# A change to a kernel

A Trainium2 kernel in Tile. Each change is traced through the code before it is run; then its result is given, and at the end why.

## The inputs

From the reference program:

~~~python
D_MODEL = 2048
BATCH = 1
SEQ = 512
DEPTH = 1
GRID_W = 64
CTX_LEN = 256
FOURIER_GROUPS = 4
FOURIER_GROUP_W = 128
FOURIER_W = FOURIER_GROUPS * FOURIER_GROUP_W
MLA_HEADS = 8
Q_RANK = 512
KV_RANK = 256
QK_NOPE = 128
QK_ROPE = 64
QK_HEAD = QK_NOPE + QK_ROPE
V_HEAD = 128
ROPE_THETA = 10000.0
AXIS_PAIRS = QK_ROPE // 4
Q_BLOCK = 128
CONV_W = 512
CONV_K = 3
N_BRANCH = 3
D_FF = ((8 * D_MODEL // 3 + 255) // 256) * 256
N_MOD = 6
RMS_EPS = 1e-6
OFF_F = 0
OFF_CQ = OFF_F + FOURIER_W
OFF_CKV = OFF_CQ + Q_RANK
OFF_KR = OFF_CKV + KV_RANK
OFF_CX = OFF_KR + QK_ROPE
OFF_CB = OFF_CX + CONV_W
OFF_CC = OFF_CB + CONV_W
OFF_G = OFF_CC + CONV_W
N_IN = OFF_G + N_BRANCH * D_MODEL
kernel_name = "hybrid_fourier_mla_shortconv_dit"
_first_inputs = setup_inputs
_narrow_inputs = setup_inputs
~~~

The reference program's inputs, by name, type and shape:

~~~text
x: float32 [1, 512, 2048]
c: float32 [1, 2048]
ctx: float32 [1, 256, 2048]
c_ctx: float32 [2048]
w_ada: float32 [1, 2048, 12288]
b_ada: float32 [1, 12288]
norm_mix: float32 [1, 2048]
norm_ffn: float32 [1, 2048]
w_in: float32 [1, 2048, 9024]
b_gate: float32 [1, 6144]
q_a_norm: float32 [1, 512]
kv_a_norm: float32 [1, 256]
w_uq: float32 [1, 512, 1536]
w_ukv: float32 [1, 256, 2048]
q_norm: float32 [1, 192]
k_norm: float32 [1, 192]
w_f_out: float32 [1, 512, 2048]
w_mla_out: float32 [1, 1024, 2048]
conv_w: float32 [1, 3, 512]
w_conv_out: float32 [1, 512, 2048]
w_out: float32 [1, 2048, 2048]
w_ffn_gate: float32 [1, 2048, 5632]
w_ffn_up: float32 [1, 2048, 5632]
w_ffn_down: float32 [1, 5632, 2048]
~~~

## The kernel

This version passes the check below. Parts that the changes do not touch are left out, as marked.

~~~python
import math
from contextlib import ExitStack
import concourse.bass as bass
import concourse.tile as tile
from concourse import mybir
from concourse.masks import make_identity
from concourse._compat import with_exitstack
F32 = mybir.dt.float32
F32R = mybir.dt.float32r
BF16 = mybir.dt.bfloat16
AF = mybir.ActivationFunctionType
ALU = mybir.AluOpType
AX = mybir.AxisListType
PS = bass.MemoryType.PSUM
DR = bass.MemoryType.DRAM
P = 128
T = 512
D = 2048
KT = D // P
NCTX = 256
DFF = 5632
H = 8
NOPE = 128
ROPE = 64
KEYS = T + NCTX
OFF_CQ, OFF_CKV, OFF_CX, OFF_CB, OFF_CC, OFF_G = 512, 1024, 1344, 1856, 2368, 2880
EPS = 1e-6
@with_exitstack
def hybrid_block(ctx: ExitStack, tc: tile.TileContext, I, out):
    nc = tc.nc
    mul, add, sub = ALU.mult, ALU.add, ALU.subtract
    w_ada, w_in = I["w_ada"][0], I["w_in"][0]
    w_uq, w_ukv = I["w_uq"][0], I["w_ukv"][0]
    const = ctx.enter_context(tc.tile_pool(name="const", bufs=1))
    tmp = ctx.enter_context(tc.tile_pool(name="tmp", bufs=3))
    small = ctx.enter_context(tc.tile_pool(name="small", bufs=2))
    ypool = ctx.enter_context(tc.tile_pool(name="ypool", bufs=8))
    dram = ctx.enter_context(tc.tile_pool(name="dram", bufs=1, space=DR))
    padr = ctx.enter_context(tc.tile_pool(name="padr", bufs=1, side="right"))
    for pool, n in ((const, 56), (padr, 56)):
        pad = pool.tile([P, n], F32, name="pad")
        nc.gpsimd.memset(pad, 0.0)
    def t2(name="t2"):
        return tmp.tile([P, 512], F32, tag="t2", name=name)
    def yt(name, dt):
        return ypool.tile([P, 2, 512], dt, tag="yt", name=name)
    def tk(t):
        return slice(t * P, (t + 1) * P)
    def split_load(src, a, n):
        raw = stage.tile([P, a, n], F32, tag="raw", name="raw")
        nc.sync.dma_start(raw, src)
        hi = stage.tile([P, a, n], F32R, tag="whi", name="whi")
        lo = stage.tile([P, a, n], F32R, tag="wlo", name="wlo")
        nc.scalar.copy(hi, raw)
        nc.vector.tensor_tensor(lo, raw, hi.bitcast(F32), op=sub)
        return hi, lo
    def wblk(w, k0, nk, c0, n):
        return split_load(w[k0 * P:(k0 + nk) * P, c0:c0 + n].rearrange("(k p) n -> p k n", p=P), nk, n)
    def mm3(ps, a, b, start, stop):
        nc.tensor.matmul(ps, a[0], b[0], start=start, stop=False)
        nc.tensor.matmul(ps, a[1], b[0], start=False, stop=False)
        nc.tensor.matmul(ps, a[0], b[1], start=False, stop=stop)
    def split_to(hi, lo, src):
        nc.scalar.copy(hi, src)
        nc.vector.tensor_tensor(lo, src, hi.bitcast(F32), op=sub)
    ident = const.tile([P, P], F32, name="ident")
    make_identity(nc, ident)
    ones = const.tile([P, P], F32, name="ones")
    nc.vector.memset(ones, 1.0)
    mhalf = const.tile([P, 8], F32, name="mhalf")
    nc.vector.memset(mhalf, -0.5)
    cols = const.tile([P, P], F32, name="cols")
    cols2 = const.tile([P, P], F32, name="cols2")
    C_C, C_CC, C_NM, C_NF, C_BG, C_QA, C_KVA, C_QN, C_KN = 0, 16, 32, 48, 64, 112, 116, 118, 119
    C2_BA, C2_CW = 0, 96
    def rsq(dst, v):
        nc.gpsimd.tensor_tensor(dst, v, mhalf[:, :v.shape[-1]], op=ALU.pow)
    silc = const.tile([P, 32], F32, name="silc")
    modc = const.tile([P, 4, 16], F32, name="modc")
    a2 = const.tile([P, 16], F32, name="a2")
    AL = const.tile([P, KT, 2], F32, name="AL")
    SH = const.tile([P, KT, 2], F32, name="SH")
    gqk = const.tile([P, 1], F32, name="gqk")
    st_q = const.tile([P, 4], F32, name="st_q")
    rcq = const.tile([P, 4], F32, name="rcq")
    rcq2 = const.tile([P, 4], F32, name="rcq2")
    st_kv = const.tile([P, 6], F32, name="st_kv")
    rkv = const.tile([P, 6], F32, name="rkv")
    rkv2 = const.tile([P, 6], F32, name="rkv2")
    krss = const.tile([P, 6], F32, name="krss")
    krot = const.tile([P, 6, ROPE], F32, name="krot")
    spx = [dram.tile([P, 2, 512], F32, name=f"spx{i}") for i in range(8)]
    spa = [dram.tile([P, 512], F32, name=f"spa{i}") for i in range(KT)]
    spg = [dram.tile([P, 512], F32, name=f"spg{i}") for i in range(KT)]
    spn = [[dram.tile([P, 2, 512], F32, name=f"spn{c}_{i}") for i in range(8)] for c in range(3)]
    spf = [dram.tile([P, 3, 256], F32, name=f"spf{i}") for i in range(DFF // 256)]
    spt = [dram.tile([P, 2, 4, 256], F32, name=f"spt{i}") for i in range(DFF // 256)]
    actx = ExitStack()
    actp = actx.enter_context(tc.tile_pool(name="act1", bufs=16, reuse_waits="tile"))
    stage = actx.enter_context(tc.tile_pool(name="stage1", bufs=3, reuse_waits="tile"))
    sx = ExitStack()
    spool = sx.enter_context(tc.tile_pool(name="spool", bufs=6, reuse_waits="tile"))
    rx = ExitStack()
    rawpool = rx.enter_context(tc.tile_pool(name="rawpool", bufs=5, side="right", reuse_waits="tile"))
    psx = ExitStack()
    psp = psx.enter_context(tc.tile_pool(name="ps0", bufs=5, space=PS, reuse_waits="tile"))
    def bank(tag, name, bufs):
        return psp.tile([P, 512], F32, tag=tag, name=name, bufs=bufs)
    def act(name, dt):
        return actp.tile([P, 2, 512], dt, tag="act", name=name)
    order = ExitStack()
    order.enter_context(tc.manual_schedule(engines={mybir.EngineType.SP}))
    xs = small.tile([P, 4, 2], F32, name="xs", bufs=1)
    xT = [yt(f"xT{i}", F32) for i in range(8)]
    def load_tok(src, nt, half, ss, poolf):
        r = []
        for t in range(nt):
            x = poolf()
            nc.sync.dma_start(x, src[t * P:(t + 1) * P, half * 1024:(half + 1) * 1024])
            r.append(x)
        tok_stats(r, half, ss)
        return r
    def tok_stats(r, half, ss):
        for t, x in enumerate(r):
            junk = tmp.tile([P, 1024], BF16, tag="junk", name="junk", bufs=1)
            nc.scalar.activation(junk, x, AF.Square, accum_out=ss[:, t, half:half + 1])
    xr_ = [load_tok(I["x"][0], 4, 0, xs, lambda: spool.tile([P, 1024], F32, tag="s", name="xtok")),
           load_tok(I["x"][0], 4, 1, xs, lambda: actp.tile([P, 1024], F32, tag="act", name="xtok"))]
    rows = t2("rows")
    rows2 = t2("rows2")
    def load_rows(dst, r0, ap, n):
        (nc.scalar if dst is rows else nc.gpsimd).dma_start(dst[r0:r0 + n, :P], ap)
# ... lines 133 to 143 left out
    def x_tr(half):
        r = xr_[half]
        for k in range(8):
            kt = half * 8 + k
            pt = bank("tp", "ptx", 2)
            for t in range(4):
                nc.tensor.transpose(pt[:, t * P:(t + 1) * P], r[t][:, k * P:(k + 1) * P], ident)
            if half == 0 or k % 2 == 0:
                nc.vector.tensor_copy(xT[kt // 2][:, kt % 2], pt)
            else:
                nc.scalar.copy(xT[kt // 2][:, kt % 2], pt)
# ... lines 155 to 163 left out
    cst = [actp.tile([P, 8, P], F32R, tag="act", name=f"cst{i}") for i in range(2)]
# ... lines 165 to 171 left out
    def bcast_rows(dst, rs, n):
        pt = bank("tp", "ptb", 2)
        for t in range(n):
            dg = small.tile([P, P], F32, tag="dg", name="dg", bufs=2)
            nc.vector.tensor_scalar(dg, ident, rs[:, t:t + 1], None, op0=mul)
            nc.tensor.matmul(pt[:, t * P:(t + 1) * P], ones, dg, start=True, stop=True)
        nc.vector.tensor_copy(dst, pt[:, :n * P])
    def row_rstd(ss, n, width):
        ms = small.tile([P, 8], F32, tag="ms", name="ms")
        nc.vector.tensor_tensor(ms[:, :n], ss[:, :, 0], ss[:, :, 1], op=add)
        nc.vector.tensor_scalar(ms[:, :n], ms[:, :n], 1.0 / width, EPS, op0=mul, op1=add)
        rs = small.tile([P, 8], F32, tag="rs", name="rs")
        rsq(rs[:, :n], ms[:, :n])
        return rs
    rbc = spool.tile([P, 512], F32, tag="rbc", name="rbc", bufs=1)
# ... lines 187 to 191 left out
    rbc_c = spool.tile([P, NCTX], F32, tag="rbcc", name="rbc_c", bufs=1)
    POOL_UNITS = (0, 2, 4)
    fps = [bank("ps", f"fps{t}", 5) for t in range(4)]
    fq = []
    def f_step(n=1):
        for _ in range(n):
            if fq:
                c, j, t, fw = fq.pop(0)
                mm3(fps[t], (hh[c][:, j, tk(t)], hl[c][:, j, tk(t)]), fw,
                    c == 0 and j == 0, c == 7 and j == 1)
    for c in range(8):
        gv = bank("gv", "gv", 1) if c % 2 else bank("ps", "gv", 5)
        late = []
        for k2 in range(8):
            if k2 % 2:
                raw = stage.tile([P, 2, 2, 256], F32, tag="raw", name="raws")
            else:
                raw = rawpool.tile([P, 2, 2, 256], F32, tag="raws", name="raws", bufs=4)
            for s in range(2):
                nc.sync.dma_start(raw[:, :, s], w_ada[k2 * 256:(k2 + 1) * 256, s * D + c * 256:s * D + (c + 1) * 256]
                                  .rearrange("(k p) n -> p k n", p=P))
            rf = raw.rearrange("p k s n -> p k (s n)")
            hi = stage.tile([P, 2, 512], F32R, tag="whi", name="whi")
            lo = stage.tile([P, 2, 512], F32R, tag="wlo", name="wlo")
            nc.scalar.copy(hi, rf)
            eng = nc.gpsimd if k2 in POOL_UNITS else nc.vector
            eng.tensor_tensor(lo, rf, hi.bitcast(F32), op=sub)
            for j in range(2):
                kt = 2 * k2 + j
                nc.tensor.matmul(gv, cst[kt // 8][:, kt % 8], hi[:, j], start=kt == 0, stop=False)
            late.append((k2, lo))
            f_step()
            if len(late) > 1 or k2 == 7:
                for u, lo in late:
                    for j in range(2):
                        kt = 2 * u + j
                        nc.tensor.matmul(gv, cst[kt // 8][:, kt % 8], lo[:, j], start=False, stop=kt == KT - 1)
                late = []
        g4 = t2("g4")
# ... lines 231 to 234 left out
        gs = small.tile([P, 4, 2, 2], F32, tag="gs", name="gs")
        nc.vector.tensor_copy(gs.rearrange("p a b c -> p (a b c)"), pt[:, :16])
        g2 = small.tile([P, 4, 2], F32, tag="g2", name="g2")
# ... lines 238 to 253 left out
        rawf = stage.tile([P, 2, 512], F32, tag="raw", name="rawf")
        nc.sync.dma_start(rawf, w_in[2 * c * P:2 * (c + 1) * P, 0:512].rearrange("(k p) n -> p k n", p=P))
        for j in range(2):
            fhi = rawpool.tile([P, 512], F32R, tag="fhi", name="fhi", bufs=3)
            flo = rawpool.tile([P, 512], F32R, tag="flo", name="flo", bufs=3)
            split_to(fhi, flo, rawf[:, j])
            fq += [(c, j, t, (fhi, flo)) for t in range(4)]
    f_step(8)
    Fh = [spool.tile([P, 2, 512], F32R, tag="s", name=f"Fh{i}") for i in range(2)]
    Fl = [spool.tile([P, 2, 512], F32R, tag="s", name=f"Fl{i}") for i in range(2)]
    for t in range(4):
        split_to(Fh[t // 2][:, t % 2], Fl[t // 2][:, t % 2], fps[t])
    def hk(kt, sl=slice(None)):
        return hh[kt // 2][:, kt % 2, sl], hl[kt // 2][:, kt % 2, sl]
    mod_steps = []
    mod_acc = [None]
    def mod_step(b, kt):
        raw = stage.tile([P, 1024], F32, tag="raw", name="raw")
        nc.sync.dma_start(raw, w_ada[kt * P:(kt + 1) * P, 2 * D + b * 1024:2 * D + (b + 1) * 1024])
        if kt == 0:
            mod_acc[0] = apool.tile([P, 1024], F32, tag="macc", name="macc", bufs=1)
            nc.vector.tensor_scalar(mod_acc[0], raw, silc[:, 0:1], None, op0=mul)
        else:
            nc.vector.scalar_tensor_tensor(mod_acc[0], raw, silc[:, kt:kt + 1], mod_acc[0], op0=mul, op1=add)
        if kt == KT - 1:
            acc = mod_acc[0]
            pt = bank("tp", "ptm", 2)
            hi = stage.tile([P, 2, 512], F32R, tag="whi", name="mhi")
            lo = stage.tile([P, 2, 512], F32R, tag="wlo", name="mlo")
            split_to(hi, lo, acc.rearrange("p (a n) -> p a n", a=2))
            for i in range(2):
                nc.tensor.matmul(pt, sel[:, i], hi[:, i], start=i == 0, stop=False)
                nc.tensor.matmul(pt, sel[:, i], lo[:, i], start=False, stop=i == 1)
            r2 = t2("r2")
            nc.vector.tensor_copy(r2[:2], pt[:2])
# ... lines 289 to 298 left out
    def mods(n=1):
        for _ in range(n):
            if mod_steps:
                mod_step(*mod_steps.pop(0))
    rx.close()
    cqx = ExitStack()
    cqp = cqx.enter_context(tc.tile_pool(name="cqp", bufs=4, side="right", reuse_waits="tile"))
    cqr = [spool.tile([P, 2, 512], F32, tag="s", name=f"cqr{i}") for i in range(2)]
    ctok = [[None, None], [None, None]]
    cqps = [bank("ps", f"cqp{t}", 5) for t in range(4)]
    for k2 in range(8):
        w = wblk(w_in, 2 * k2, 2, OFF_CQ, 512)
        nc.sync.dma_start(spx[k2], xT[k2])
        if 2 <= k2 < 6:
            i, t = (k2 - 2) // 2, k2 % 2
            ctok[i][t] = ypool.tile([P, 1024], F32, tag="yt", name="ctok")
            nc.sync.dma_start(ctok[i][t], I["ctx"][0][tk(t), i * 1024:(i + 1) * 1024])
        for j in range(2):
            kt = 2 * k2 + j
            for t in range(4):
                mm3(cqps[t], hk(kt, tk(t)), (w[0][:, j], w[1][:, j]), kt == 0, kt == KT - 1)
    for t in range(4):
        junk = tmp.tile([P, 1024], BF16, tag="junk", name="junk", bufs=1)
# ... lines 322 to 326 left out
    cqT = [[cqp.tile([P, 512], F32R, tag="cq3", name=f"cqT{j}{s}", bufs=8) for s in range(2)] for j in range(4)]
# ... lines 328 to 335 left out
    cs = small.tile([P, 2, 2], F32, name="cs", bufs=1)
# ... lines 337 to 339 left out
    for q in range(4):
        hch[q] = ypool.tile([P, 4, NCTX], F32R, tag="yt", name=f"hch{q}")
        hcl[q] = ypool.tile([P, 4, NCTX], F32R, tag="yt", name=f"hcl{q}")
# ... lines 343 to 357 left out
    for k2 in range(8):
        w = wblk(w_in, 2 * k2, 2, OFF_CKV, 320)
        for j in range(2):
            kt = 2 * k2 + j
            ww = (w[0][:, j], w[1][:, j])
            for t in range(6):
                lhs = hk(kt, tk(t)) if t < 4 else (hch[kt // 4][:, kt % 4, tk(t - 4)], hcl[kt // 4][:, kt % 4, tk(t - 4)])
                mm3(kvp[t][:, :320], lhs, ww, kt == 0, kt == KT - 1)
    kvr = [spool.tile([P, 3, 320], F32, tag="s", name=f"kvr{i}") for i in range(2)]
    for t in range(6):
        junk = tmp.tile([P, 1024], BF16, tag="junk", name="junk", bufs=1)
# ... lines 369 to 373 left out
    psp = psx.enter_context(tc.tile_pool(name="ps1", bufs=6, space=PS, reuse_waits="tile"))
    gx = ExitStack()
    gpool = gx.enter_context(tc.tile_pool(name="gpool", bufs=8, side="right", reuse_waits="tile"))
# ... lines 377 to 380 left out
    def rope_tables(pool, gain, name):
        cs = t2("rcs")[:, :256].rearrange("p (t s f) -> p t s f", t=4, s=2)
        nc.sync.dma_start(cs, I["rope"].rearrange("(t p) (s f) -> p t s f", p=P, s=2))
        gb = const.tile([P, ROPE], F32, name="gb" + name)
        nc.sync.dma_start(gb, gain[0, NOPE:].partition_broadcast(P))
        C = pool.tile([P, 4, ROPE], F32, tag="C" + name, name="C" + name, bufs=1)
        S = pool.tile([P, 4, ROPE], F32, tag="S" + name, name="S" + name, bufs=1)
# ... lines 388 to 392 left out
        nc.vector.tensor_tensor(S[:, :, 32:], cs[:, :, 1], g1, op=mul)
        return C, S, gb
    Ck, Sk, gk = rope_tables(gpool, I["k_norm"], "k")
    for t in range(6):
        kr = kvr[t // 3][:, t % 3, 256:320]
        if t < 4:
            a = small.tile([P, 2, ROPE], F32, tag="ra", name="ra")
            b = small.tile([P, 2, ROPE], F32, tag="rb", name="rb")
# ... lines 401 to 403 left out
            nc.vector.tensor_tensor(krot[:, t], a[:, 0], b[:, 0], op=add)
        else:
            nc.vector.tensor_tensor(krot[:, t], kr, gk, op=mul)
    ckvT = [[cqp.tile([P, KEYS], F32R, tag="cq2", name=f"ckvT{j}{s}", bufs=4) for s in range(2)] for j in range(2)]
# ... lines 408 to 417 left out
    TH = T // 2 + 2
    G = [ypool.tile([P, 2, 2, 272], F32R, tag="yt", name=f"G{g}")[:, :, :, :TH] for g in range(4)]
    for tr in range(2):
        gp = [bank("ps", f"gp{g}", 6) for g in range(4)]
        for u in range(2):
            w = split_load(I["dft_t"][tr, u * 256:(u + 1) * 256].rearrange("(k p) n -> p k n", p=P), 2, TH)
            for j in range(2):
                t = 2 * u + j
                for g in range(4):
                    gsl = tk(g)
                    mm3(gp[g][:, :TH], (Fh[u][:, j, gsl], Fl[u][:, j, gsl]), (w[0][:, j], w[1][:, j]), t == 0, t == 3)
        for g in range(4):
            split_to(G[g][:, 0, tr], G[g][:, 1, tr], gp[g][:, :TH])
    dc = split_load(I["dft_c"].rearrange("s p n -> p s n"), 2, P)
    fTh = [yt(f"fTh{i}", F32R) for i in range(2)]
    fTl = [yt(f"fTl{i}", F32R) for i in range(2)]
    for g in range(4):
        pa = bank("ps", "pa", 6)
        pb = bank("ps", "pb", 6)
        mm3(pa[:, :TH], (dc[0][:, 0], dc[1][:, 0]), (G[g][:, 0, 0], G[g][:, 1, 0]), True, True)
        mm3(pb[:, :TH], (dc[0][:, 1], dc[1][:, 1]), (G[g][:, 0, 1], G[g][:, 1, 1]), True, True)
        sa = t2("sa")
        f = t2("f")
        nc.scalar.copy(sa[:, :257], pa[:, :257])
        nc.vector.tensor_tensor(f[:, :257], sa[:, :257], pb[:, :257], op=sub)
        nc.vector.tensor_tensor(f[:, 257:512], sa[:, 255:0:-1], pb[:, 255:0:-1], op=add)
        split_to(fTh[g // 2][:, g % 2], fTl[g // 2][:, g % 2], f)
    gx.close()
    sx.close()
    kv0p = cqx.enter_context(tc.tile_pool(name="kv0p", bufs=2, side="right", reuse_waits="tile"))
    ax = ExitStack()
    apool = ax.enter_context(tc.tile_pool(name="apool", bufs=2, side="right", reuse_waits="tile"))
    sel = apool.tile([P, 2, P], F32R, tag="sel", bufs=1, name="sel")
# ... lines 451 to 453 left out
    def proj_pair(w, c0, nkt, rhs, name, side=0):
        pp = [bank("ps", name, 6) for _ in range(2)]
        for k0 in range(0, nkt, 4):
            ww = wblk(w, k0, 4, c0, 256)
            mods(side)
            for k in range(4):
                kt = k0 + k
                for n in range(2):
                    mm3(pp[n], (ww[0][:, k, tk(n)], ww[1][:, k, tk(n)]), rhs(kt), kt == 0, kt == nkt - 1)
        return pp
    vTh = [yt(f"vTh{i}", F32R) for i in range(2)]
    vTl = [yt(f"vTl{i}", F32R) for i in range(2)]
    for i in range(2):
        cc = proj_pair(w_in, OFF_CC + 256 * i, KT, hk, "pcc", 1)
        cx = proj_pair(w_in, OFF_CX + 256 * i, KT, hk, "pcx", 1)
        ys = []
        for n in range(2):
            ct = 2 * i + n
            wv = [cols2[:, C2_CW + 4 * k + ct:C2_CW + 4 * k + ct + 1] for k in range(3)]
            uu = apool.tile([P, 512], F32, tag="cu", name="cu", bufs=2)
            yy = apool.tile([P, 512], F32, tag="cy", name="cy", bufs=2)
# ... lines 475 to 481 left out
        for n in range(2):
            nc.vector.tensor_tensor(ys[n], ys[n], cb[n], op=mul)
            split_to(vTh[i][:, n], vTl[i][:, n], ys[n])
    def fk(kt):
        return fTh[kt // 2][:, kt % 2], fTl[kt // 2][:, kt % 2]
    def vk(kt):
        return vTh[kt // 2][:, kt % 2], vTl[kt // 2][:, kt % 2]
    def gate(b, j, n, pp):
        s = apool.tile([P, 512], F32, tag="sg", name="sg", bufs=4)
        nc.scalar.activation(s, pp, AF.Sigmoid, bias=cols[:, C_BG + b * 16 + 2 * j + n:C_BG + b * 16 + 2 * j + n + 1])
        return s
    for j in range(8):
        c0 = 256 * j
# ... lines 495 to 502 left out
        for n in range(2):
            nc.vector.tensor_tensor(s2[n], s2[n], yc[n], op=mul)
            nc.gpsimd.tensor_tensor(s0[n], s0[n], s2[n], op=add)
            nc.sync.dma_start(spa[2 * j + n], s0[n])
        g1 = proj_pair(w_in, OFF_G + D + c0, KT, hk, "pg1", 1)
        for n in range(2):
            s1 = gate(1, j, n, g1[n])
            nc.sync.dma_start(spg[2 * j + n], s1)
    mods(200)
    raw = stage.tile([P, 2, 512], F32, tag="raw", name="raw")
    nc.sync.dma_start(raw, w_ukv[:, :512].rearrange("(k p) n -> p k n", p=P))
    kv0 = [kv0p.tile([P, 2, 512], F32R, tag="kv0", name=f"kv0{s}", bufs=2) for s in range(2)]
    split_to(kv0[0], kv0[1], raw)
    ax.close()
    actx.close()
    psx.close()
    bx = ExitStack()
    bpool = bx.enter_context(tc.tile_pool(name="bpool", bufs=4, reuse_waits="tile"))
    stage = bx.enter_context(tc.tile_pool(name="stageb", bufs=2, reuse_waits="tile"))
    rpool = bx.enter_context(tc.tile_pool(name="rpool", bufs=2, side="right", reuse_waits="tile"))
    psx = ExitStack()
    psp = psx.enter_context(tc.tile_pool(name="ps2", bufs=2, space=PS, reuse_waits="tile"))
    Cq, Sq, _ = rope_tables(rpool, I["q_norm"], "q")
    heads, attn = {}, []
    def prep(hp):
        kT = [bpool.tile([P, 4, KEYS], F32R, tag="kT", name=f"kT{s}") for s in range(2)]
        vv = [[bpool.tile([P, 3, 2, P], F32R, tag="vh", name=f"vh{u}"),
               kv0p.tile([P, 3, 2, P], F32R, tag="kv0", name=f"vl{u}", bufs=2) if hp == H // 2 - 1
               else ypool.tile([P, 3, 2, P], F32R, tag="yt", name=f"vl{u}")] for u in range(2)]
        qT = [bpool.tile([P, 4 - 2 * s, 512], F32R, tag=f"qT{s}", name=f"qT{s}", bufs=2) for s in range(2)]
        sq = small.tile([P, 4, 2], F32, tag="sq", name="sq")
        qsc = small.tile([P, 4, 2], F32, tag="qsc", name="qsc")
        heads[hp] = (qT, kT, vv, qsc)
        W = {}
        def kv_mm(t):
            if t == 0:
                W["kv"] = kv0 if hp == 0 else wblk(w_ukv, 0, 2, hp * 512, 512)
            kvw = W["kv"]
            if hp == 0 and t % 2:
                ps = psp.tile([P, 2, 512], F32, tag="sc", name="kvps", bufs=2)[:, 0]
            else:
                ps = bank("mm", "kvps", 2)
            for kt in range(2):
                mm3(ps, (ckvT[kt][0][:, tk(t)], ckvT[kt][1][:, tk(t)]), (kvw[0][:, kt], kvw[1][:, kt]), kt == 0, kt == 1)
            p3 = ps.rearrange("p (h s d) -> p h s d", h=2, s=2)
            ss = small.tile([P, 2], F32, tag="kss", name="kss")
            junk = tmp.tile([P, 1024], BF16, tag="junk", name="junk", bufs=1)
# ... lines 550 to 552 left out
            rk = small.tile([P, 2], F32, tag="rk", name="rk")
# ... lines 554 to 557 left out
            kn = small.tile([P, 2], F32, tag="kn", name="kn")
            nc.gpsimd.tensor_scalar(kn, rk, rkv[:, t:t + 1], None, op0=mul)
            ks = t2("ks")
            for h in range(2):
                nc.scalar.activation(ks[:, tk(h)], p3[:, h, 0], AF.Copy, scale=kn[:, h:h + 1])
                nc.gpsimd.tensor_scalar(ks[:, 256 + P * h:256 + P * h + P].rearrange("p (u d) -> p u d", u=2),
                                        krot[:, t].unsqueeze(1).broadcast_to([P, 2, ROPE]), rk[:, h:h + 1], None, op0=mul)
            return ks
        def kv_tr(t, ks):
            pt = bank("tp", "ptk", 2)
            for i in range(4):
                nc.tensor.transpose(pt[:, tk(i)], ks[:, tk(i)], ident)
            pn = pt[:, :256].rearrange("p (a b) -> p a b", a=2)
            kh, kl = kT[0][:, :2, tk(t)], kT[1][:, :2, tk(t)]
            nc.scalar.activation(kh, pn, AF.Copy, scale=gqk)
            nc.vector.scalar_tensor_tensor(kl, pn, gqk, kh.bitcast(F32), op0=mul, op1=sub)
            split_to(kT[0][:, 2:, tk(t)], kT[1][:, 2:, tk(t)], pt[:, 256:].rearrange("p (a b) -> p a b", a=2))
        def q_mm(t):
            if t == 0:
                W["q"] = [wblk(w_uq, 2 * i, 2, hp * 384, 384) for i in range(2)]
            if hp == 0 and t % 2:
                ps = psp.tile([P, 2, 512], F32, tag="sc", name="qps", bufs=2)[:, 0]
            else:
                ps = bank("mm", "qps", 2)
            for kt in range(4):
                w = W["q"][kt // 2]
                mm3(ps[:, :384], (cqT[kt][0][:, tk(t)], cqT[kt][1][:, tk(t)]), (w[0][:, kt % 2], w[1][:, kt % 2]), kt == 0, kt == 3)
            p3 = ps[:, :384].rearrange("p (h d) -> p h d", h=2)
            junk = tmp.tile([P, 1024], BF16, tag="junk", name="junk", bufs=1)
# ... lines 587 to 590 left out
            ra = small.tile([P, 2, ROPE], F32, tag="ra", name="ra")
            rb = small.tile([P, 2, ROPE], F32, tag="rb", name="rb")
# ... lines 593 to 596 left out
            nc.vector.tensor_tensor(qs[:, 256:].rearrange("p (h u d) -> p h u d", h=2, u=2),
                                    ra.unsqueeze(2).broadcast_to([P, 2, 2, ROPE]),
                                    rb.unsqueeze(2).broadcast_to([P, 2, 2, ROPE]), op=add)
            return qs
        def q_tr(t, qs):
            pt = bank("tp", "ptq", 2)
# ... lines 603 to 615 left out
        for mmf, trf, n in ((kv_mm, kv_tr, 6), (q_mm, q_tr, 4)):
            for t in range(n):
# ... lines 618 to 620 left out
                prev = (trf, t, r)
                yield
        prev[0](*prev[1:])
        yield
    def scores(i):
        hp, h, qt = i // 8, i // 4 % 2, i % 4
        qT, kT, vv, qsc = heads[hp]
        sc = psp.tile([P, 2, 512], F32, tag="sc", name="sc", bufs=2)
        for half in range(2):
            ksl = slice(384 * half, 384 * half + 384)
            o = sc[:, half, :384]
            mm3(o, (qT[0][:, h, tk(qt)], qT[1][:, h, tk(qt)]), (kT[0][:, h, ksl], kT[1][:, h, ksl]), True, False)
            for s in range(2):
                nc.tensor.matmul(o, qT[0][:, 2 + h, tk(qt)], kT[s][:, 2 + h, ksl], start=False, stop=s == 1)
        s3 = sc[:, :, :384]
        mx = small.tile([P, 1], F32, tag="mx", name="mx")
        nc.vector.reduce_max(mx, s3, axis=AX.XY)
        nb = small.tile([P, 1], F32, tag="nb", name="nb")
        nc.vector.tensor_scalar(nb, mx, qsc[:, qt, h:h + 1], -1.0, op0=mul, op1=mul)
        pr = rpool.tile([P, 2, 384], F32, tag="pr", name="pr")
        sm = small.tile([P, 1], F32, tag="sm", name="sm")
        nc.scalar.activation(pr, s3, AF.Exp, bias=nb, scale=qsc[:, qt, h:h + 1], accum_out=sm)
        ri = small.tile([P, 1], F32, tag="ri", name="ri")
        nc.vector.reciprocal(ri, sm)
        nc.vector.tensor_scalar(pr, pr, ri, None, op0=mul)
        return pr
    def transp(i, pr, PT):
        for half in range(2):
            pt = bank("tp", "ptp", 2)
            for b in range(3):
                nc.tensor.transpose(pt[:, tk(b)], pr[:, half, tk(b)], ident)
            p3t = pt[:, :384].rearrange("p (a b) -> p a b", a=3)
            split_to(PT[half][0][:, :, tk(i % 2)], PT[half][1][:, :, tk(i % 2)], p3t)
    def weigh(i, PT):
        hp, h, qp = i // 8, i // 4 % 2, i % 4 // 2
        vv = heads[hp][2]
        if hp == len(attn):
            attn.append((yt(f"ath{hp}", F32R), yt(f"atl{hp}", F32R)))
        av = bank("mm", "avps", 2)
        for kt in range(6):
            v = vv[kt // 3]
            mm3(av[:, :256], (v[0][:, kt % 3, h], v[1][:, kt % 3, h]), (PT[kt // 3][0][:, kt % 3], PT[kt // 3][1][:, kt % 3]),
                kt == 0, kt == 5)
        o = slice(256 * qp, 256 * qp + 256)
        split_to(attn[hp][0][:, h, o], attn[hp][1][:, h, o], av[:, :256])
    for _ in prep(0):
        pass
    NI = 4 * H
# ... lines 669 to 671 left out
    for i in range(NI):
        if i % 8 == 0 and i // 8 + 1 < H // 2:
            nxt = prep(i // 8 + 1)
        if i % 2 == 0:
            PTs[i // 2] = [[rpool.tile([P, 3, 256], F32R, tag=f"PT{s}", name=f"PT{s}", bufs=3) for s in range(2)]
                           for _ in range(2)]
        if i + 1 < NI:
            prs[i + 1] = scores(i + 1)
        if i % 2 == 0 and i > 0:
            weigh(i - 1, PTs.pop(i // 2 - 1))
        transp(i, prs.pop(i), PTs[i // 2])
        next(nxt, None)
        if i % 8 in (1,3,5,6):
            next(nxt, None)
    weigh(NI - 1, PTs.pop(NI // 2 - 1))
    psx.close()
    bx.close()
    cqx.close()
    act2x = ExitStack()
    actp = act2x.enter_context(tc.tile_pool(name="act2", bufs=16, reuse_waits="tile"))
    stage = act2x.enter_context(tc.tile_pool(name="stage2", bufs=3, reuse_waits="tile"))
    ex = ExitStack()
    ep = ex.enter_context(tc.tile_pool(name="ep1", bufs=2, side="right", reuse_waits="tile"))
    psx = ExitStack()
    psp = psx.enter_context(tc.tile_pool(name="ps3", bufs=6, space=PS, reuse_waits="tile"))
    def ak(kt):
        return attn[kt // 2][0][:, kt % 2], attn[kt // 2][1][:, kt % 2]
    mh, ml = [], []
    for j in range(8):
# ... lines 701 to 703 left out
        for n in range(2):
            g = ep.tile([P, 512], F32, tag="lg", name="lg", bufs=4)
            a = ep.tile([P, 512], F32, tag="la", name="la", bufs=4)
            nc.sync.dma_start(g, spg[2 * j + n])
            nc.sync.dma_start(a, spa[2 * j + n])
            ld.append((g, a))
        ym = proj_pair(I["w_mla_out"][0], 256 * j, 8, ak, "pym")
        for n in range(2):
            g, a = ld[n]
            nc.vector.tensor_tensor(g, g, ym[n], op=mul)
            nc.gpsimd.tensor_tensor(a, a, g, op=add)
            split_to(mh[j][:, n], ml[j][:, n], a)
    def mk(kt):
        return mh[kt // 2][:, kt % 2], ml[kt // 2][:, kt % 2]
    ex.close()
    MS = (0, 3, 2, 5, 4, 6, 1)
    FO = (0, 2, 6, 4, 3, 1, 5)
    wg, wu, wd = I["w_ffn_gate"][0], I["w_ffn_up"][0], I["w_ffn_down"][0]
    NP = DFF // 256
    CH = ((0, 6), (6, 8), (14, 8))
    wx = ExitStack()
    wpool = wx.enter_context(tc.tile_pool(name="wforms", bufs=3, side="right", reuse_waits="tile"))
    raws, forms = {}, {}
    seq = [[("u" if w else "g", j, "h", (wg, wu)[w], 0, 8) for w in (0, 1)] for j in range(NP)]
    seq = [seq[0]] + [[b] for p in seq[1:-1] for b in p] + [seq[-1]]
    for q, (p0, n_p) in enumerate(CH):
        d = [(q, j, q, wd, 2 * p0, n_p) for j in range(8)]
        seq += [d[0:2]] + [[b] for b in d[2:6]] + ([d[6:8]] if q < 2 else [[b] for b in d[6:8]])
    G = []
    for bs in seq:
        G += [(b, c) for c in range(bs[0][5] // 2) for b in bs]
    def load_w(i):
        if i < len(G):
            (_, j, _, w, r0, _), c = G[i]
            r0 = (r0 + 4 * c) * P
            raws[i] = wpool.tile([P, 2, 4, P], F32, tag="raw", name="raw", bufs=2)
            nc.sync.dma_start(raws[i].rearrange("p u (b q) n -> p (u b) (q n)", b=2),
                              w[r0:r0 + 4 * P, 256 * j:256 * j + 256].rearrange("(k p) n -> p k n", p=P))
    def form_w(i):
        if i < len(G):
            r = raws.pop(i)
            f = wpool.tile([P, 2, 4, P], F32, tag="wsum", name="wsum", bufs=2)
            nc.gpsimd.tensor_tensor(f[:, :, 0:2], r[:, :, 1:3], r[:, :, 3:4].broadcast_to([P, 2, 2, P]), op=add)
            nc.gpsimd.tensor_tensor(f[:, :, 2], f[:, :, 0], r[:, :, 2], op=add)
            nc.gpsimd.tensor_tensor(f[:, :, 3], f[:, :, 2], r[:, :, 0], op=add)
            hi = wpool.tile([P, 2, 7, P], F32R, tag="fhi", name="whi")
            lo = wpool.tile([P, 2, 7, P], F32R, tag="flo", name="wlo")
            split_to(hi[:, :, 0:3], lo[:, :, 0:3], r[:, :, 0:3])
            split_to(hi[:, :, 3:7], lo[:, :, 3:7], f)
            forms[i] = (hi, lo)
    ex = ExitStack()
    ep = ex.enter_context(tc.tile_pool(name="ep2", bufs=2, side="right", reuse_waits="tile"))
    xa = [None] * 8
    sqa = ep.tile([P, 512], F32, tag="sqa", name="sqa", bufs=1)
    nc.vector.scalar_tensor_tensor(a2, modc[:, 2], 1.0, cols[:, C_NF:C_NF + 16], op0=add, op1=mul)
    pms = bank("tp", "pms", 2)
    def mk(kt):
        return mh[kt // 2][:, kt % 2], ml[kt // 2][:, kt % 2]
    def sumsq(s, start, stop):
        for t in range(4):
            nc.tensor.matmul(pms[:, t:t + 1], s[:, tk(t)], ones[:, :1], start=start and t == 0, stop=stop and t == 3)
    order = ExitStack()
    for j in range(8):
        xr = ep.tile([P, 2, 512], F32, tag="xr", name="xr", bufs=1)
        nc.sync.dma_start(xr, spx[j])
        if j == 7:
            sumsq(sqa, True, False)
        po = proj_pair(I["w_out"][0], 256 * j, KT, mk, "pwo")
        xn = ep.tile([P, 2, 512], F32, tag="xn", name="xn", bufs=1)
        xa[j] = yt(f"xa{j}", F32)
        if j == 7:
            order.enter_context(tc.manual_schedule())
            load_w(3)
            load_w(4)
        for n in range(2):
            kt = 2 * j + n
            nc.vector.scalar_tensor_tensor(xn[:, n], po[n], modc[:, 0, kt:kt + 1], xr[:, n], op0=mul, op1=add)
            if kt == 0:
                nc.scalar.activation(sqa, xn[:, n], AF.Square)
            else:
                s = t2("sq2")
                nc.scalar.activation(s, xn[:, n], AF.Square)
                if j < 7:
                    nc.gpsimd.tensor_tensor(sqa, sqa, s, op=add)
                else:
                    sumsq(s, False, n == 1)
        for n in range(2):
            nc.scalar.activation(xa[j][:, n], xn[:, n], AF.Copy, scale=a2[:, 2 * j + n:2 * j + n + 1])
        nc.sync.dma_start(spn[0][j], xn)
        if j in (3, 4, 5):
            load_w(j - 3)
            form_w(j - 3)
    ms = small.tile([P, 8], F32, tag="ms", name="ms")
    nc.vector.tensor_scalar(ms[:, :4], pms[:, :4], 1.0 / D, EPS, op0=mul, op1=add)
    rs = small.tile([P, 8], F32, tag="rs", name="rs")
    rsq(rs[:, :4], ms[:, :4])
    rb2 = bank("tp", "ptb", 2)
    for t in range(4):
        dg = ep.tile([P, P], F32, tag="dg2", name="dg2", bufs=4)
        nc.vector.tensor_scalar(dg, ident, rs[:, t:t + 1], None, op0=mul)
        nc.tensor.matmul(rb2[:, tk(t)], ones, dg, start=True, stop=True)
    rbs = tmp.tile([P, 512], F32, tag="junk", name="rbs", bufs=1)
    def norm(c, rb):
        h = xa[c]
        if c == 0:
            for j in range(2):
                nc.vector.tensor_tensor(h[:, j], h[:, j], rb, op=mul)
        else:
            nc.vector.tensor_tensor(h, h, rb.unsqueeze(1).broadcast_to([P, 2, 512]), op=mul)
        for j in range(2):
            nc.scalar.activation(h[:, j], h[:, j], AF.Identity, bias=modc[:, 1, 2 * c + j:2 * c + j + 1])
# ... lines 815 to 820 left out
    mpool = mx_.enter_context(tc.tile_pool(name="mpool", bufs=8, reuse_waits="tile"))
    psx = ExitStack()
    psp = psx.enter_context(tc.tile_pool(name="ps4", bufs=2, space=PS, reuse_waits="tile"))
    mv, arr = {}, {}
    def load_t(q, p):
        m = mv[q, p] = mpool.tile([P, 2, 7, 256], F32R, tag="mv", name=f"mv{p}")
        arr[q, p] = yt("araw", F32).rearrange("p a (b n) -> p (a b) n", b=2)
        nc.sync.dma_start(arr[q, p][:, 0:3], spf[CH[q][0] + p])
        nc.sync.dma_start(m[:, :, 3:7].bitcast(F32), spt[CH[q][0] + p])
    def split_t(q, p):
        m = mv[q, p]
        split_to(m[:, 0, 0:3], m[:, 1, 0:3], arr.pop((q, p))[:, 0:3])
    def sums(b):
        ta = t2("ta").rearrange("p (a n) -> p a n", a=2)
        tb = t2("tb").rearrange("p (a n) -> p a n", a=2)
        nc.gpsimd.tensor_tensor(ta, b[:, 3:4].broadcast_to([P, 2, 256]), b[:, 1:3], op=sub)
        return ta, tb
    def sums2(b, ta, tb):
        nc.vector.tensor_tensor(tb[:, 1], b[:, 1], ta[:, 1], op=sub)
        nc.vector.tensor_tensor(tb[:, 0], b[:, 0], tb[:, 1], op=sub)
    def split_sums(h, l, ta, tb):
        nc.scalar.copy(h[:, 1:3], ta)
        nc.scalar.copy(h[:, 0:4:3], tb)
        nc.vector.tensor_tensor(l[:, 1:3], ta, h[:, 1:3].bitcast(F32), op=sub)
        nc.vector.tensor_tensor(l[:, 0:4:3], tb, h[:, 0:4:3].bitcast(F32), op=sub)
    def form_h(p):
        b = xa[p].rearrange("p k (h t) -> p (k h) t", h=2)
        m = mv["h", p] = mpool.tile([P, 2, 7, 256], F32R, tag="mv", name=f"mv{p}")
        if p == 0:
            split_to(m[:, 0, 0:2], m[:, 1, 0:2], b[:, 0:2])
            split_to(m[:, 0, 2], m[:, 1, 2], b[:, 2])
            t = sums(b)
        else:
            t = sums(b)
            split_to(m[:, 0, 0:3], m[:, 1, 0:3], b[:, 0:3])
        if p < 6:
            norm(p + 2, rbs)
        sums2(b, *t)
        split_sums(m[:, 0, 3:7], m[:, 1, 3:7], *t)
    def products(sp, hi, lo, q, c, n_p):
        for u in range(2):
            m = mv[q, 2 * c + u]
            first, last = c + u == 0, 2 * c + u == n_p - 1
            for f in FO:
                o = sp[:, f]
                nc.tensor.matmul(o, hi[:, u, f], m[:, 0, MS[f]], start=first and f % 2 == 0, stop=False, skip_group_check=True)
                nc.tensor.matmul(o, lo[:, u, f], m[:, 0, MS[f]], start=False, stop=False, skip_group_check=True)
                nc.tensor.matmul(o, hi[:, u, f], m[:, 1, MS[f]], start=False, stop=last, skip_group_check=True)
    def recombine(sp, out):
        wk = yt("wk", F32).rearrange("p a (b n) -> p (a b) n", b=2)
        nc.scalar.copy(wk[:, 0], sp[:, 2])
        nc.vector.tensor_tensor(wk[:, 1], sp[:, 5], wk[:, 0], op=sub)
        nc.vector.tensor_tensor(wk[:, 2:4], sp[:, 3:5], wk[:, 1:2].broadcast_to([P, 2, 256]), op=add)
        nc.vector.tensor_tensor(out[:, 0], sp[:, 0], wk[:, 0], op=add)
        nc.vector.tensor_tensor(out[:, 1], sp[:, 6], wk[:, 2], op=sub)
        nc.vector.tensor_tensor(out[:, 2], sp[:, 1], wk[:, 3], op=add)
        nc.vector.tensor_tensor(out[:, 3], sp[:, 4], wk[:, 2], op=add)
    halves = {}
    def load_x(kind, j):
        xds[j] = yt("xd", F32)
        nc.sync.dma_start(xds[j], spn[kind][j])
    def close_block(kind, j, sp, wait):
        o = yt("fo", F32)
        ob = o.rearrange("p a (b n) -> p (a b) n", b=2)
        recombine(sp, ob)
        if kind == "g":
            yield
            nc.scalar.activation(ob, ob, AF.Silu)
            halves[j] = ob
        elif kind == "u":
            yield
            g = halves.pop(j)
            nc.gpsimd.tensor_tensor(g, g, ob, op=mul)
            nc.sync.dma_start(spf[j], g[:, 0:3])
            yield
            t = sums(g)
            sums2(g, *t)
            yield
            h, l = [yt(n, F32R).rearrange("p a (b n) -> p (a b) n", b=2) for n in ("th", "tl")]
            split_sums(h, l, *t)
            nc.sync.dma_start(spt[j][:, 0], h.bitcast(F32))
            nc.sync.dma_start(spt[j][:, 1], l.bitcast(F32))
        else:
            xd = xds.pop(j)
            if wait:
                for n in range(2):
                    kt = 2 * j + n
                    nc.vector.scalar_tensor_tensor(xd[:, n], o[:, n], modc[:, 3, kt:kt + 1], xd[:, n], op0=mul, op1=add)
                if kind < 2:
                    nc.sync.dma_start(spn[kind + 1][j], xd)
                    return
                for _ in range(wait):
                    yield
            pt = (sp if wait else psp.tile([P, 8, 256], F32, tag="sp", name="pto"))[:, 0:4]
            ot = yt("ot", F32).rearrange("p a (b n) -> p (a b) n", b=2)
            for n in range(2):
                if not wait:
                    kt = 2 * j + n
                    nc.vector.scalar_tensor_tensor(xd[:, n], o[:, n], modc[:, 3, kt:kt + 1], xd[:, n], op0=mul, op1=add)
                for t in range(4):
                    nc.tensor.transpose(pt[:, t, n * P:(n + 1) * P], xd[:, n, tk(t)], ident)
            nc.scalar.copy(ot[:, 0:2], pt[:, 0:2])
            if wait:
                nc.scalar.copy(ot[:, 2:4], pt[:, 2:4])
            else:
                nc.vector.tensor_copy(ot[:, 2:4], pt[:, 2:4])
            nc.sync.dma_start(out[:, 256 * j:256 * j + 256].rearrange("(t p) d -> p t d", p=P), ot)
    beside, xds = {}, {}
    def at(i, *w):
        beside.setdefault(i, []).append(w)
    for p in range(2, 8):
        at(p - 2, form_h, p)
    for q in range(3):
        i0 = next(i for i, (b, c) in enumerate(G) if b[0] == q)
        n0 = (-6, -5, -4, -2, -1, 1, 2, 4) if q != 1 else (-8, -7, -4, -3, -2, 0, 1, 3)
        for p in range(CH[q][1]):
            at(i0 + n0[p], load_t, q, p)
            at(i0 + n0[p] + 1, split_t, q, p)
    norm(1, rbs)
    form_h(0)
    form_h(1)
    sps, closing = {}, []
    for i, (b, c) in enumerate(G):
        for x in list(closing):
            if next(x, 0) == 0:
                closing.remove(x)
        if i:
            load_w(i + 4)
            form_w(i + 2)
        for w in beside.pop(i, ()):
            w[0](*w[1:])
        if c == 0:
            sps[b[:2]] = psp.tile([P, 8, 256], F32, tag="sp", name="pf" + {"g": "g", "u": "u"}.get(b[0], "d"))
        last = c == b[5] // 2 - 1
        if last and b[0] not in ("g", "u"):
            load_x(b[0], b[1])
        products(sps[b[:2]], *forms.pop(i), b[2], c, b[5])
        if last:
            closing.append(close_block(b[0], b[1], sps.pop(b[:2]), 0 if i == len(G) - 1 else 1 if b[1] == 0 else 2))
    for x in closing:
        for _ in x:
            pass
    order.close()
    psx.close()
    mx_.close()
    wx.close()
_INS = ["x", "c", "ctx", "c_ctx", "w_ada", "b_ada", "norm_mix", "norm_ffn", "w_in", "b_gate", "q_a_norm", "kv_a_norm",
        "w_uq", "w_ukv", "q_norm", "k_norm", "w_f_out", "w_mla_out", "conv_w", "w_conv_out", "w_out",
        "w_ffn_gate", "w_ffn_up", "w_ffn_down"]
def _tables():
    import numpy as np
    t = np.arange(T)
    inv = (np.float32(10000.0) ** (-np.arange(16, dtype=np.float32) / np.float32(16))).astype(np.float32)
    ang = np.concatenate([(t // 64)[:, None].astype(np.float32) * inv, (t % 64)[:, None].astype(np.float32) * inv], axis=1)
    rope = np.concatenate([np.cos(ang), np.sin(ang)], axis=1).astype(np.float32)
    a = 2 * np.pi * ((t[:, None] * np.arange(T // 2 + 2)[None]) % T) / T
    dft_t = np.stack([np.cos(a), np.sin(a)]).astype(np.float32)
    n = np.arange(P)
    b = 2 * np.pi * ((n[:, None] * n[None]) % P) / P
    dft_c = (np.stack([np.cos(b), np.sin(b)]) / math.sqrt(T * P)).astype(np.float32)
    return {"rope": rope, "dft_t": dft_t, "dft_c": dft_c}
def kernel(**inputs):
    import numpy as _np
    import concourse.bacc as _bacc
    import concourse.tile as _tile
    from concourse import mybir as _mybir
    from concourse.bass_utils import run_bass_kernel_spmd as _run
    nc = _bacc.Bacc("TRN2", target_bir_lowering=False, num_devices=1, dynamic_dma_scratch_size=2048)
    arrays, aps = {}, {}
    given = {n: inputs[n] for n in _INS}
    given.update(_tables())
    for name, v in given.items():
        a = _np.ascontiguousarray(v)
        arrays[f"in_{name}_dram"] = a
        aps[name] = nc.dram_tensor(f"in_{name}_dram", a.shape, _mybir.dt.from_np(a.dtype), kind="ExternalInput").ap()
    o = nc.dram_tensor("out_0_dram", (T, D), _mybir.dt.from_np(_np.dtype("float32")), kind="ExternalOutput").ap()
    with _tile.TileContext(nc, schedule_with_timeline_sim=True) as tc:
        hybrid_block(tc, aps, o)
    r = _run(nc, [arrays], core_ids=[0])
    return r.results[0]["out_0_dram"].reshape(1, T, D)
~~~

## The check

Each version is built for the chip and then run in the instruction-level simulator with its race detector on. The run must end, and the outputs must be finite and agree with the reference within bounds. A version can fail by a data race, a semaphore race, a deadlock, NaN or inf, wrong values, a read of memory that it has not written, or a refusal by the build. The simulator fills memory that was never written with NaN and refuses most reads of bytes that still belong to an earlier tile. Tile gives a tile its slot at its first write; tiles of one tag take their slots in the order in which the code first writes them, while other ready work may be reordered; a deadlock over slots is found when the kernel is built. The race detector takes semaphore waits and drains, with what follows from them, as order. Queue order serves between TensorE's matmuls and transposes, except in the row-tile case below; on another engine it does not order a compute instruction's write after an earlier compute instruction's read, whatever the distance. It also counts as data races, when nothing orders them, two engines on one PSUM bank and 32-partition quadrant, reads included; two matmuls from different row tiles of one tiling mode into one bank and quadrant; and two Pool instructions in which different Q7 cores both read or both write the same 16 partitions, the cores being counted from each operand's start partition. A wait on an engine's compute instruction covers its earlier compute instructions. Most reads of SBUF or PSUM bytes last written under another tensor's name are refused, padding included.

## Change 1, to the kernel above

~~~diff
--- before.py
+++ after.py
@@ -732,6 +732,7 @@
     G = []
     for bs in seq:
         G += [(b, c) for c in range(bs[0][5] // 2) for b in bs]
+    PL = 8
     def load_w(i):
         if i < len(G):
             (_, j, _, w, r0, _), c = G[i]
@@ -742,15 +743,18 @@
     def form_w(i):
         if i < len(G):
             r = raws.pop(i)
+            hi = wpool.tile([P, 2, 7, P], F32R, tag="fhi", name="whi")
+            lo = wpool.tile([P, 2, 7, P], F32R, tag="flo", name="wlo")
+            forms[i] = (hi, lo)
+            if i < PL:
+                split_to(hi[:, :, 0:4], lo[:, :, 0:4], r)
+                return
             f = wpool.tile([P, 2, 4, P], F32, tag="wsum", name="wsum", bufs=2)
             nc.gpsimd.tensor_tensor(f[:, :, 0:2], r[:, :, 1:3], r[:, :, 3:4].broadcast_to([P, 2, 2, P]), op=add)
             nc.gpsimd.tensor_tensor(f[:, :, 2], f[:, :, 0], r[:, :, 2], op=add)
             nc.gpsimd.tensor_tensor(f[:, :, 3], f[:, :, 2], r[:, :, 0], op=add)
-            hi = wpool.tile([P, 2, 7, P], F32R, tag="fhi", name="whi")
-            lo = wpool.tile([P, 2, 7, P], F32R, tag="flo", name="wlo")
             split_to(hi[:, :, 0:3], lo[:, :, 0:3], r[:, :, 0:3])
             split_to(hi[:, :, 3:7], lo[:, :, 3:7], f)
-            forms[i] = (hi, lo)
     ex = ExitStack()
     ep = ex.enter_context(tc.tile_pool(name="ep2", bufs=2, side="right", reuse_waits="tile"))
     xa = [None] * 8
@@ -847,16 +851,27 @@
         b = xa[p].rearrange("p k (h t) -> p (k h) t", h=2)
         m = mv["h", p] = mpool.tile([P, 2, 7, 256], F32R, tag="mv", name=f"mv{p}")
         if p == 0:
-            split_to(m[:, 0, 0:2], m[:, 1, 0:2], b[:, 0:2])
-            split_to(m[:, 0, 2], m[:, 1, 2], b[:, 2])
-            t = sums(b)
+            for j in range(2):
+                split_to(m[:, 0, 2 * j:2 * j + 2], m[:, 1, 2 * j:2 * j + 2], b[:, 2 * j:2 * j + 2])
         else:
-            t = sums(b)
-            split_to(m[:, 0, 0:3], m[:, 1, 0:3], b[:, 0:3])
+            split_to(m[:, 0, 0:4], m[:, 1, 0:4], b)
         if p < 6:
             norm(p + 2, rbs)
+    def form_hs(p):
+        b = xa[p].rearrange("p k (h t) -> p (k h) t", h=2)
+        m = mv["h", p]
+        t = sums(b)
         sums2(b, *t)
         split_sums(m[:, 0, 3:7], m[:, 1, 3:7], *t)
+    def plain(sp, hi, lo, c):
+        for u in range(2):
+            m = mv["h", 2 * c + u]
+            for k in range(2):
+                for n in range(2):
+                    q = 2 * k + n
+                    mm3(sp[:, 2 * n:2 * n + 2].rearrange("p a n -> p (a n)"), (hi[:, u, q], lo[:, u, q]),
+                        [m[:, x, 2 * k:2 * k + 2].rearrange("p a n -> p (a n)") for x in range(2)],
+                        c + u + k == 0, c == 3 and u + k == 2)
     def products(sp, hi, lo, q, c, n_p):
         for u in range(2):
             m = mv[q, 2 * c + u]
@@ -879,9 +894,28 @@
     def load_x(kind, j):
         xds[j] = yt("xd", F32)
         nc.sync.dma_start(xds[j], spn[kind][j])
+    def spill(j, g):
+        nc.sync.dma_start(spf[j], g[:, 0:3])
+        yield
+        t = sums(g)
+        sums2(g, *t)
+        yield
+        h, l = [yt(n, F32R).rearrange("p a (b n) -> p (a b) n", b=2) for n in ("th", "tl")]
+        split_sums(h, l, *t)
+        nc.sync.dma_start(spt[j][:, 0], h.bitcast(F32))
+        nc.sync.dma_start(spt[j][:, 1], l.bitcast(F32))
     def close_block(kind, j, sp, wait):
+        if (kind, j) == ("u", 0):
+            g = halves.pop(j)
+            nc.vector.tensor_tensor(g, g, sp[:, 0:4], op=mul)
+            yield from spill(j, g)
+            return
         o = yt("fo", F32)
         ob = o.rearrange("p a (b n) -> p (a b) n", b=2)
+        if (kind, j) == ("g", 0):
+            nc.scalar.activation(ob, sp[:, 0:4], AF.Silu)
+            halves[j] = ob
+            return
         recombine(sp, ob)
         if kind == "g":
             yield
@@ -891,15 +925,7 @@
             yield
             g = halves.pop(j)
             nc.gpsimd.tensor_tensor(g, g, ob, op=mul)
-            nc.sync.dma_start(spf[j], g[:, 0:3])
-            yield
-            t = sums(g)
-            sums2(g, *t)
-            yield
-            h, l = [yt(n, F32R).rearrange("p a (b n) -> p (a b) n", b=2) for n in ("th", "tl")]
-            split_sums(h, l, *t)
-            nc.sync.dma_start(spt[j][:, 0], h.bitcast(F32))
-            nc.sync.dma_start(spt[j][:, 1], l.bitcast(F32))
+            yield from spill(j, g)
         else:
             xd = xds.pop(j)
             if wait:
@@ -930,6 +956,8 @@
         beside.setdefault(i, []).append(w)
     for p in range(2, 8):
         at(p - 2, form_h, p)
+    for p in range(8):
+        at(min(p + 2, 8), form_hs, p)
     for q in range(3):
         i0 = next(i for i, (b, c) in enumerate(G) if b[0] == q)
         n0 = (-6, -5, -4, -2, -1, 1, 2, 4) if q != 1 else (-8, -7, -4, -3, -2, 0, 1, 3)
@@ -954,7 +982,10 @@
         last = c == b[5] // 2 - 1
         if last and b[0] not in ("g", "u"):
             load_x(b[0], b[1])
-        products(sps[b[:2]], *forms.pop(i), b[2], c, b[5])
+        if i < PL:
+            plain(sps[b[:2]], *forms.pop(i), c)
+        else:
+            products(sps[b[:2]], *forms.pop(i), b[2], c, b[5])
         if last:
             closing.append(close_block(b[0], b[1], sps.pop(b[:2]), 0 if i == len(G) - 1 else 1 if b[1] == 0 else 2))
     for x in closing:
~~~

### Trace

1. The diff in order.
- `PL = 8` names the first eight weight groups.
- `form_w`: for `i < PL` it splits raw `r` into slots 0:4 of the `fhi`/`flo` tiles and returns without `wsum`. Otherwise the work is the same, with the tile() calls moved up.
- `form_h`: splits all four quarters of `xa[p]` into `m[:, x, 0:4]`. The sums move to the new `form_hs`, which writes `m[:, x, 3:7]`.
- `plain`: matmuls into `sp[:, 0:4]`, the first two banks of an `sp` tile.
- `spill` holds the former tail of "u". `close_block` gains branches for ("u",0) and ("g",0).
- `at(min(p + 2, 8), form_hs, p)` schedules the sums.
- The main loop picks `plain` for `i < PL`.

2. Does `i < 8` name exactly the blocks that `close_block` treats specially? `seq[0]` is the pair [g0, u0] with 8 in field 5, so c runs 0..3 and b alternates: G[0]=(g0,0), G[1]=(u0,0), G[6]=(g0,3), G[7]=(u0,3). G[8] is (g1,0). Eight groups, both blocks complete, so the sets match.

3. Weight layout. `load_w` views the raw tile as `"p u (b q) n -> p (u b) (q n)"` with b=2, from `"(k p) n -> p k n"`. Thus `r[:, u, 2*b+q]` holds row tile 4c+2u+b and column half q. In `plain`, `q = 2 * k + n` picks row k and column half n. Its partner `mv["h", 2 * c + u]`, slots 2k:2k+2, comes from `xa[p]` viewed as `"p k (h t) -> p (k h) t"`: feature tile 2(2c+u)+k = 4c+2u+k, all 512 tokens. The contraction indices agree. At c=0,u=0,k=0 it is tile 0; at c=1,u=1,k=0 tile 6; at c=3,u=1,k=1 tile 15.

4. PSUM. `sp` is [P,8,256] fp32, 8 KiB, four banks. `sp[:, 2n:2n+2]` is 2 KiB: bank 0 for n=0, bank 1 for n=1, 512 columns each. Is each bank started once? `c + u + k == 0` holds once per n, and `mm3` puts start only on its first matmul. The two accumulation groups are in different banks, so neither start clears the other's bits; the Trainium skill's PSUM page makes the cleared region one bank by the quadrants written. Stop is at c=3, u=1, k=1, once per n. The g0 and u0 tiles are separate slots (bufs=2, 16 KiB together). Banks 2 and 3 stay unwritten, and both readers take `sp[:, 0:4]` only.

5. Result layout. Index 2n+h in `sp` is column half n and token half h. `ob` is "(a b)" of [P,2,512], the same order `recombine` makes. `activation(ob, sp[:, 0:4])` and `tensor_tensor(g, g, sp[:, 0:4])` have [P,4,256] on each side. ScalarE and VectorE may read PSUM, and the multiply has only one PSUM input. Legal.

6. Slot 3 of `m` is written twice: first as raw quarter 3, then by `h[:, 0:4:3]`, which is slots 3 and 6 of seven. Does any `plain` come after its overwrite in program order? `beside` runs before the products at the same i.
- p=0,1 are used at i=0,1; `form_hs` at i=2,3.
- p=2,3 are used at i=2,3; `form_hs` at 4,5.
- p=4,5 are used at 4,5; `form_hs` at 6,7.
- p=6,7 are used at 6,7; `form_hs` at 8,8.

Every overwrite follows both readers. The engines differ (ScalarE and VectorE write, TensorE reads), but these are accesses of one tile, so Tile's write-after-read tracking supplies the wait. Hazards on the ScalarE copy of slot 3 also include VectorE's earlier `hi.bitcast(F32)` read, tracked alike.

7. Are the sums ready for `products`? The first `products` is i=8, reading p=0,1. At i=8 `form_hs(6)` and `form_hs(7)` run before it, and all others earlier. `m` slots 0:3 come from `form_h` and 3:7 from `form_hs`: all seven written. `form_h(p)` runs at p-2 (p=7 at i=5) while `plain` needs p=6,7 at i=6.

8. Does `form_hs` read the right `xa[p]`? `norm(p)` runs in `form_h(p-2)` for p of 2 and above, and `norm(1, rbs)` is printed. The call for c=0 is in left-out lines before `mpool`, and the diff does not move it. Nothing printed rewrites `xa[p]` after its norm.

9. Slots of tag `yt`, 8 in all, filled by `xa[0..7]`, whose life is now longer. Could a new `yt` be wanted before an `xa` is released in program order? The first is `fo` of g0: its closer is appended at i=6 and first runs at the top of i=7. By then `form_hs(0..4)` were issued (i=2..6), so five slots are releasable. u0 at i=8 takes no `yt`; `th`/`tl` come at i=10, after all `xa` reads. `load_t` belongs to the down blocks, far later. No slot cycle.

10. Generators. g0's branch returns without a yield, so `next(x, 0)` gives 0 and it is removed; `halves[0]` is set at i=7. u0's last group is i=7, so its first `next` is at i=8 and `halves.pop(0)` finds it. Then spf DMA; i=9 sums; i=10 `th`/`tl`, spt DMAs. Kinds 0..2 never equal the special tuples.

11. Tag `t2`, bufs=3: each `form_hs` uses `ta` and `tb` and finishes them before the next. The open pair of u0 lives from i=9 to i=10, after the last `form_hs` at i=8. No third holder stands between.

12. Weight slots. `fhi`/`flo` bufs=3: `form_w(3)` at i=1 waits for group 0, read by `plain` at i=0. `raw` bufs=2: `load_w(5)` at i=1 is issued on SP before `form_w(3)`, whose readers free the slot. Those readers are now a ScalarE copy and a VectorE subtract, and neither waits for load 5. They need the `fhi`/`flo` slots from `plain(0)`, whose inputs were formed earlier. No cycle. Slots 4:7 of the early `hi`/`lo` are never written, and `plain` reads q in 0..3 only.

13. SP order. At i=8 the spf DMA now precedes `load_w(12)` and waits for the multiply, hence for `plain(7)`, hence for `forms[7]`, formed at i=5 from raw 7 loaded at i=3. It is behind nothing that needs it.

14. PSUM reuse. g1's `sp` first write at i=8 needs g0's tile, last read by the Silu at i=7. u1's at i=12 needs u0's tile, read at i=8. `products` starts every bank with even f first (FO 0,2,6,4), before f=3,1,5 in the same banks, so the bits left by `plain` are cleared. While VectorE reads u0's banks, TensorE writes the other slot: no bank shared.

15. Weighing. Space is unchanged: no new tag, no larger tile. Values are the direct three-term product, in place of the seven-product form. The riskiest new access is the overwrite of `m` slot 3 by `split_sums`; `at(min(p + 2, 8), form_hs, p)` places it after both `plain` readers and before i=8. No fault was found, so the forecast is a pass, with the residue in builder checks not visible here.

Verdict before the run: it passes the check (chance of passing: 88 in 100).

### Result

The version passed the check. It also gave the right result on a Trainium2 chip.

## Why change 1 passed

A near version deadlocked:

~~~text
DeadlockException: Deadlock detected!
Tile tb_12860 (needed by I-12862, InstTensorTensor from kernel.py::843) is waiting for a slot of tag 't2' of pool 'tmp' (bufs=3); all of that tag's slots are held by ta_12842, ta_12859, tb_12843.
If the tiles on a line above must be live at the same time, raise bufs= for their tag or give some of them another tag.
  line 1028, in kernel: with _tile.TileContext(nc, schedule_with_timeline_sim=True) as tc:
~~~

From that version to this one:

~~~diff
--- before.py
+++ after.py
@@ -958,5 +958,5 @@
         at(p - 2, form_h, p)
     for p in range(8):
-        at(p + 2, form_hs, p)
+        at(min(p + 2, 8), form_hs, p)
     for q in range(3):
         i0 = next(i for i, (b, c) in enumerate(G) if b[0] == q)
~~~

The tightest place is tag `t2` of pool `tmp`, with three slots. `spill` of u0 takes `ta` and `tb` at i=9, yields, and reads them in `split_sums` only at i=10. `form_hs` needs two `t2` tiles of its own.

In the near version `at(p + 2, form_hs, p)` put `form_hs(7)` at i=9. The loop steps `closing` before `beside`, so u0's pair came first and `form_hs(7)`'s own pair brought the count to four tiles. The message shows this: `ta_12842`, `tb_12843` and `ta_12859` hold the slots, and `tb_12860`, needed by an InstTensorTensor, waits. The first two are likely u0's pair and the last two `form_hs(7)`'s; the message does not name the owners. What frees u0's pair stands later in the code, at i=10.

`at(min(p + 2, 8), form_hs, p)` moves only p=7, from 9 to 8. There `form_hs(6)` and `form_hs(7)` run one after the other, each issuing all uses of its pair before the next begins, and u0's pair opens at i=9.

The rule, from the message: tiles of one tag that must be live together may not exceed its bufs, here 3. The overwrite of `m` slot 3 stays safe, since p=6 and p=7 are last read by `plain` at i=7.

The trace in hindsight. Step 11 decided it: it placed u0's pair "from i=9 to i=10, after the last `form_hs` at i=8", exactly what the near version broke. Step 15 is false in saying the `at` line puts `form_hs` "before i=8": `min(p + 2, 8)` gives 8 for p=6 and p=7, which run at i=8 before its `products`, as step 7 has it. Step 15 also ranked the slot 3 overwrite as riskiest, while the near run shows the `t2` count was the tight place. Step 8 rested on left-out lines for the norm of `xa[0]`; the pass settles that doubt and the builder checks left open in step 15. The chip's right result is a separate run.

To carry over. When work is moved to another trip of a hand-ordered loop, count per trip the tiles of each shared tag that are live, including pairs a generator holds across a `yield`, against that tag's bufs.
